# A change to a kernel

A Trainium2 kernel in raw Bass. Each change is traced through the code before it is run; then its result is given, and at the end why.

## The inputs

From the reference program:

~~~python
D_MODEL = 1024
BATCH = 1
SEQ = 128
DEPTH = 2
DEC_BATCH = 1
DEC_SEQ = 256
PAST_LEN = 128
GRID_W = 64
ROPE_BASE = 10000.0
N_HEADS = 8
N_KV_HEADS = 2
GROUPS = N_HEADS // N_KV_HEADS
HEAD_DIM = 64
WINDOW = 128
BLOCK = 128
Q_DIM = N_HEADS * HEAD_DIM
KV_DIM = N_KV_HEADS * HEAD_DIM
POOL_SIZES = (2, 4, 8, 16)
N_POOL_GROUPS = len(POOL_SIZES)
POOL_DIM = D_MODEL // 2
POOL_GROUP_DIM = POOL_DIM // N_POOL_GROUPS
IN_DIM = Q_DIM + 2 * KV_DIM + POOL_DIM
MIX_OUT = Q_DIM + POOL_DIM
CONV_DIM = D_MODEL
CONV_WIDTH = 31
N_KEYS = 128
N_EXPERTS = N_KEYS * N_KEYS
PEER_HEADS = 8
PEER_QDIM = 256
PEER_HALF = PEER_QDIM // 2
PEER_TOPK = 16
PEER_CHUNK = 128
N_ATTN_LAYERS = (DEPTH + 1) // 2
N_CONV_LAYERS = DEPTH // 2
EPS = 1e-6
NEG = -1e30
kernel_name = "hybrid_prefix_diffusion_step"
_drawn_inputs = setup_inputs
def setup_inputs(seed: int = 0) -> dict:
    key = jax.random.key(seed)
    ks = iter(jax.random.split(key, 40))
    nrm = lambda shape, s=1.0: jax.random.normal(next(ks), shape, jnp.float32) * s
    D = D_MODEL
    L, LA, LC = DEPTH, N_ATTN_LAYERS, N_CONV_LAYERS
    return {
        'x_prompt': nrm((BATCH, SEQ, D)),
        'x_sample': nrm((DEC_BATCH, DEC_SEQ, D)),
        'c': nrm((DEC_BATCH, D)),
        'cache_k': nrm((DEC_BATCH, LA, PAST_LEN, N_KV_HEADS, HEAD_DIM)),
        'cache_v': nrm((DEC_BATCH, LA, PAST_LEN, N_KV_HEADS, HEAD_DIM)),
        'c_ctx': nrm((D,)),
        'mod_w': nrm((L, D, 6 * D), 0.5 * D ** -0.5),
        'mod_b': nrm((L, 6 * D), 0.02),
        'norm_mix_g': 1.0 + nrm((L, D), 0.1),
        'norm_ffn_g': 1.0 + nrm((L, D), 0.1),
        'w_in': nrm((LA, D, IN_DIM), D ** -0.5),
        'attn_sink': nrm((LA, N_HEADS)),
        'w_pool': nrm((LA, N_POOL_GROUPS, POOL_GROUP_DIM, POOL_GROUP_DIM), POOL_GROUP_DIM ** -0.5),
        'pool_scale': 1.0 + nrm((LA, POOL_DIM), 0.1),
        'w_out': nrm((LA, MIX_OUT, D), MIX_OUT ** -0.5),
        'conv_w1': nrm((LC, D, 2 * CONV_DIM), D ** -0.5),
        'conv_b1': nrm((LC, 2 * CONV_DIM), 0.02),
        'conv_dw': nrm((LC, CONV_WIDTH, CONV_DIM), CONV_WIDTH ** -0.5),
        'conv_dw_b': nrm((LC, CONV_DIM), 0.02),
        'conv_ln_g': 1.0 + nrm((LC, CONV_DIM), 0.1),
        'conv_ln_b': nrm((LC, CONV_DIM), 0.02),
        'conv_w2': nrm((LC, CONV_DIM, D), CONV_DIM ** -0.5),
        'conv_b2': nrm((LC, D), 0.02),
        'peer_wq': nrm((L, D, PEER_HEADS * PEER_QDIM), D ** -0.5),
        'peer_keys': nrm((L, PEER_HEADS, 2, N_KEYS, PEER_HALF), PEER_HALF ** -0.5),
        'peer_u': nrm((L, N_EXPERTS, D), D ** -0.5),
        'peer_v': nrm((L, N_EXPERTS, D), 1.0),
        'final_norm_g': 1.0 + nrm((D,), 0.1),
    }
def setup_inputs(seed=0):
    import zlib
    import numpy as np
    out = dict(_drawn_inputs(seed))
    spreads = {}
    factors = {'attn_sink': 6.1,
     'conv_b1': 4.651,
     'conv_dw_b': 3.775,
     'conv_ln_b': 4.989,
     'conv_b2': 3.75}
    for name, (base, spread) in spreads.items():
        noise = np.random.default_rng([zlib.crc32(name.encode()), seed]).standard_normal(out[name].shape)
        drawn = base * np.exp(spread * noise) if base else spread * noise
        out[name] = __import__('jax').numpy.asarray(drawn.astype(out[name].dtype))
    for name, factor in factors.items():
        out[name] = (out[name] * factor).astype(out[name].dtype)
    return out
~~~

## The kernel

This version passes the check below. Parts that the changes do not touch are left out, as marked.

~~~python
from contextlib import ExitStack
import concourse.bass as bass
from concourse import mybir
import numpy as np
ALU = mybir.AluOpType
ACT = mybir.ActivationFunctionType
AX = mybir.AxisListType
F32 = mybir.dt.float32
F32R = mybir.dt.float32r
BF16 = mybir.dt.bfloat16
U32 = mybir.dt.uint32
P = 128
D = 1024
KC = D // P
# ... lines 15 to 18 left out
DEPTH = 2
EPS = 1e-6
NEG = -1e30
GRID_W = 64
# ... lines 23 to 31 left out
PAD = max(POOL_SIZES) // 2
POOL_W = PAD + CTX + PAD + LAT + PAD
CONV_WIDTH = 31
CPAD = CONV_WIDTH // 2
CONV_IN = CPAD + CTX + CPAD + LAT + CPAD
CONV_OUT = CONV_IN - 2 * CPAD
CONV_DVE = 6
N_KEYS = 128
PEER_HEADS = 8
HS = 2 * PEER_HEADS
TOPK = 16
LOWEST = -3.0e38
NS = CTX
ND = T - NS
# ... lines 46 to 52 left out
SPAN = 16
PIECE_AT = (1, 4, 7, 10)
PIECES = len(PIECE_AT)
A_PAIRS = 4
TURN = 2 * SPAN
TURNS = N_KEYS // TURN
HOTS = 2
SETS = CHUNK // TOK
SLOTS = PEER_HEADS * TOPK
# ... lines 62 to 70 left out
assert TAIL_STEPS * TAIL_EVERY == TAIL and PER_EIGHT * (TURN // 8) % UVBUFS == 0
WBUFS = 4
WORK = 16600
# ... lines 74 to 85 stand in the diff
_m = _r = 0
for _name, _count in SEGMENTS:
# ... lines 88 to 93 left out
def since(engine, semaphore, count):
    if isinstance(count, int) and count <= 0:
        return
    engine.wait_ge(semaphore, count)
def rounds(engine, count, body, peel=False):
    if peel:
        body(0)
    with engine.Fori(int(peel), count) as i:
        body(i)
def constants():
# ... lines 104 to 107 left out
    cols = (t % GRID_W).astype(np.float32)[None, :] * freqs[:, None]
    ang = np.concatenate([rows, rows, cols, cols, rows, rows, cols, cols], 0).astype(np.float32)
    turn = np.zeros((P, P), np.float32)
# ... lines 111 to 129 left out
def build(nc, io):
    ctx = ExitStack()
    with ctx:
        def sb(name, shape, dt=F32):
            return ctx.enter_context(nc.sbuf_tensor(name, shape, dt))
        def sem(name):
            return ctx.enter_context(nc.semaphore(name))
# ... lines 137 to 146 left out
        cvec = sb("cvec", [P, KC, 2])
        keys = sb("keys", [P, HS, N_KEYS])
        mod = sb("mod", [P, MOD_BLOCKS, 2])
        mod_b = sb("mod_b", [P, MOD_BLOCKS])
# ... lines 151 to 156 left out
        cvecs = sb("cvecs", [P, 4, KC])
        gb2 = sb("gb2", [P, KC, 2])
        turn = sb("turn", [P, P])
        ident = sb("ident", [P, P])
# ... lines 161 to 171 left out
        work = sb("work", [P, WORK])
        ps = ctx.enter_context(nc.psum_tensor("ps", [P, 8, 512], F32))
        PROJ = 0
        ACC = 2
# ... lines 176 to 188 left out
        oh2 = hots[:, 2 * D:3 * D].rearrange("p (b q k) -> p b q k", b=HOTS, k=P)
        oh1 = hots[:, 3 * D:4 * D].rearrange("p (b q k) -> p b q k", b=HOTS, k=P)
        diag = hots[:, 0:CONV_WIDTH * P].rearrange("p (j k) -> p j k", k=P)
# ... lines 192 to 197 stand in the diff
            if at is not None:
                place[0] = at
            n = int(np.prod(shape))
            v = work[:, place[0]:place[0] + n]
            place[0] += n
            assert place[0] <= WORK, place[0]
            names = "abcd"[:len(shape)]
            return v if len(shape) == 1 else v.rearrange(
                f"p ({' '.join(names)}) -> p {' '.join(names)}", **dict(zip(names, shape)))
# ... lines 207 to 213 left out
        qk_at = place[0]
        qk = region(5, T)
        turned = region(5, LAT)
        v_at = place[0]
        v_nat = region(NT, P)
        u_pad = region(NG, POOL_W)
        sums_at = place[0]
# ... lines 221 to 224 left out
        p_t = ((region(512), region(ROW - 512)),
               (ga[:, :, :].rearrange("p a t -> p (a t)")[:, D:D + 512], idle[:, ROW:ROW + ROW - 512]))
        sm = region(3, 5, 3)
# ... lines 228 to 240 stand in the diff
        vals = region(NT, HS, TOPK)
        key_us = region(NT, HS, TOPK)
        key_m = region(NT, HS, TOPK).bitcast(U32)
# ... lines 244 to 258 left out
        mod_late = region(MSLOTS, D, at=4096)
# ... lines 260 to 262 left out
        c_loaded = sem("c_loaded")
        mod_raw = [sem(f"mod_raw{j}") for j in range(MSLOTS)]
        raw_ready = [sem(f"raw_ready{j}") for j in range(RING)]
        consts_ready = sem("consts_ready")
        pads_ready = sem("pads_ready")
# ... lines 268 to 276 stand in the diff
        hi_ready = sem("hi_ready")
        lo_ready = sem("lo_ready")
# ... lines 279 to 307 left out
        s_done = sem("s_done")
        s_taken = sem("s_taken")
        a_stored = [sem(f"a_stored{j}") for j in range(2)]
# ... lines 311 to 325 left out
        rows_used = sem("rows_used")
# ... lines 327 to 338 left out
        conv_taken = sem("conv_taken")
# ... lines 340 to 347 left out
        def one(ap, n):
            return ap[bass.ds(n, 1)].rearrange("a p n -> (a p) n")
# ... lines 350 to 359 left out
        block = ctx.enter_context(nc.Block())
        @block.sync
        def _(sp):
            def conditioning():
                sp.dma_start(c_all, io["c"]).then_inc(c_loaded, 16)
            def mod_load(n):
                if n >= MSLOTS:
                    sp.wait_ge(mod_summed, 2 * (n - MSLOTS + 1))
                sp.dma_start(mod_w[:, n % MSLOTS, :], one(io["mod_w"], n)).then_inc(mod_raw[n % MSLOTS], 16)
            def load(name, n, m_mod):
                sp.dma_start(raw[:, m_mod % RING, :], one(io[name], n)).then_inc(raw_ready[m_mod % RING], 16)
            def stream(name, first, count, body):
                m0, r0 = M0[name] + first, R0[name] + first
                if count == body:
                    for j in range(body):
                        sp.wait_ge(lo_ready, r0 + j - RING + 1)
                        load(name, first + j, m0 + j)
                    return
                with sp.Fori(0, count // body) as i:
# ... lines 379 to 414 stand in the diff
            for m in range(RING):
                stream("out", RING + m, 1, 1)
                mod_load(n + m)
            for layer in range(DEPTH):
                stream(f"wq{layer}", 0, RING, RING)
                if layer == 0:
                    sp.wait_ge(mod_summed, 2 * MOD_EARLY)
                    sp.dma_start(keys[:, :, :], io["keys"][0]).then_inc(keys_loaded, 16)
                stream(f"wq{layer}", RING, HS - RING, 4)
                stream(f"u{layer}", 0, N_KEYS - SPAN, 4)
                for s in range(2):
                    sp.wait_ge(g_stored[s], 16 * (layer + 1) * (NCHUNK // 2))
                    sp.wait_ge(a_stored[s], 16 * (layer * (N_KEYS // 4) + A_PAIRS // 2))
                for n in range(PIECES):
                    stream(f"u{layer}", N_KEYS - SPAN + n * (SPAN // PIECES), SPAN // PIECES, SPAN // PIECES)
                    gates(0, 0, n)
                    sp.dma_start(a_in[:, 2 * n:2 * n + 2, :].rearrange("p a t -> p (a t)"),
                                 one(a_dram, n)).then_inc(a_loaded[n], 16)
                name, v0 = f"v{layer}", M0[f"v{layer}"]
                after = ["w1", None][layer]
# ... lines 435 to 445 stand in the diff
                            return
                        sp.wait_ge(block_done, i * TURN + (v0 + j + 1))
                        if not final or j < TURN - RING:
                            load(name, i * TURN + (j + RING), v0 + j)
                        else:
                            load(after, j - (TURN - RING), v0 + j)
# ... lines 452 to 477 stand in the diff
            sp.wait_ge(out_stored, 16 * KC // 2)
            sp.wait_ge(state_out, 32)
        @block.gpsimd
        def _(pool):
# ... lines 482 to 485 left out
            def low(r, m):
                pool.wait_ge(hi_ready, r + 1)
                nc.gpsimd.tensor_tensor(w_lo[:, m % RING, :], raw[:, m % RING, :],
                                        w_hi[:, m % RING, :].bitcast(F32), ALU.subtract).then_inc(lo_ready, 1)
# ... lines 490 to 510 left out
            def settle(ins):
                steps[0] += 1
                ins.then_inc(window_done, 1)
                pool.wait_ge(window_done, steps[0])
            tt = nc.gpsimd.tensor_tensor
            src, dst = u_pad, sum_a
# ... lines 517 to 552 left out
        def _(act):
            order = [0]
            def settle(ins):
                order[0] += 1
                ins.then_inc(act_order, 1)
                act.wait_ge(act_order, order[0])
            def high(i, step, m, wait_free=True):
                count = i * (16 * step // RING) + 16 * (m // RING + 1)
                act.wait_ge(raw_ready[m % RING], count)
                if wait_free:
                    act.wait_ge(block_done, i * step + (m - RING + 1))
                nc.scalar.activation(w_hi[:, m % RING, :], raw[:, m % RING, :], ACT.Copy).then_inc(hi_ready, 1)
            def ahead(i, step, m):
                if not any(M0[v] <= m + LEAD < M0[v] + N_KEYS for v in ("v0", "v1")):
                    high(i, step, m + LEAD, wait_free=m + LEAD >= RING)
            def projected(i, step, m):
                act.wait_ge(block_done, i * step + (m + 1))
            def conditioning(n):
                act.wait_ge(c_loaded, 16 * n)
                nc.scalar.activation(c_all, c_all, ACT.Silu).then_inc(c_ready, 1)
            act.wait_ge(consts_ready, 1)
# ... lines 574 to 579 stand in the diff
                nc.scalar.activation(unused[:, :], ones[:, 0:1], function)
# ... lines 581 to 586 left out
            def normalise(n):
                root(T)
# ... lines 589 to 597 stand in the diff
                for k in range(KC):
# ... lines 599 to 603 left out
            def high_operand(k):
# ... lines 605 to 611 stand in the diff
                        projected(i, 4, m0 + j)
                        for g, start, n in SEGS:
                            k = i * 4 + j
                            col = bass.ds(i * 4 + ((layer * 6 + part) * KC + j), 1)
# ... lines 616 to 621 left out
            def attention():
# ... lines 623 to 635 left out
                for c in range(10):
# ... lines 637 to 644 left out
                    src = ps[:, PROJ + (R0["in"] + c) % 2, :]
                    if c < 5:
                        last = nc.scalar.activation(qk[:, c, :], src[:, 0:T], ACT.Copy)
                    elif c < 9:
                        for g, start, n in SEGS:
                            at = PAD * (g + 1) + start
# ... lines 651 to 763 left out
            def experts(layer):
# ... lines 765 to 769 left out
                def weight(i, per, q):
                    at = bass.ds(i * per + q, 1)
# ... lines 772 to 780 left out
                def with_table(i):
                    for j in range(2 * SETS):
# ... lines 783 to 790 left out
                        nc.scalar.activation(
                            stage[:, s, :, tok:tok + TOK].rearrange("p k t -> p t k"),
                            ps[:, ACC, :].rearrange("p (t k) -> p t k", k=N_KEYS), ACT.Copy).then_inc(g_taken, 1)
# ... lines 794 to 799 left out
                rounds(act, GBLOCKS // (2 * SETS), with_table, peel=layer == 0)
                for j in range(TAIL):
                    plain(0, UBLOCKS + GBLOCKS + j, 1)
# ... lines 803 to 810 stand in the diff
                            act.wait_ge(w_ready, i * 8 + (layer * N_KEYS + j + 1))
                            n = j // 2
                            act.dma_start(a_in[:, 2 * n:2 * n + 2, :].rearrange("p a t -> p (a t)"),
                                          one(a_dram, i * A_PAIRS + (n + A_PAIRS))).then_inc(a_loaded[n], 16)
# ... lines 815 to 841 left out
        def _(dve):
            order = [0]
            def settle(ins):
                order[0] += 1
                ins.then_inc(dve_order, 1)
                dve.wait_ge(dve_order, order[0])
            tt = nc.vector.tensor_tensor
            ts = nc.vector.tensor_scalar
            stt = nc.vector.scalar_tensor_tensor
            def broad(ap, shape, *axes):
                for a in axes:
                    ap = ap.unsqueeze(a)
                return ap.broadcast_to(shape)
# ... lines 855 to 876 stand in the diff
                    layer, which = NORMS[n]
                    at = (layer * 6 + 3 * which + 1) * KC
                    last = stt(scales[:, n], mod[:, at:at + KC, :], 1.0, broad(gains[:, n, :], [P, KC, 2], 2),
                               ALU.add, ALU.mult)
                last.then_inc(scales_ready, 1)
# ... lines 882 to 895 left out
            def scale_of(bank, width):
                ts(stat[:, 0, 0:width], ps[:, bank, 0:width], 1.0 / D, EPS, ALU.mult, ALU.add).then_inc(var_ready, 1)
                inverse_root(roots[0], width)
                roots[0] += 1
            def normalise(n):
# ... lines 901 to 903 left out
                if n == 2 * DEPTH:
                    for k in range(KC):
# ... lines 906 to 919 stand in the diff
                        cols = slice(start, start + count)
                        last = stt(hf[:, k, cols], x[:, k, cols], scales[:, n, k, g:g + 1], r[:, cols], ALU.mult, ALU.mult)
                    last.then_inc(z_ready, 1)
                def low(k):
                    parts[0] += 1
                    dve.wait_ge(hi_part, parts[0])
                    for g, start, count in SEGS:
                        cols = slice(start, start + count)
# ... lines 928 to 931 left out
            def low_operand(k):
                parts[0] += 1
                dve.wait_ge(hi_part, parts[0])
                tt(h_lo[:, k, :], hf[:, k, :], h_hi[:, k, :].bitcast(F32), ALU.subtract).then_inc(operand_ready, 1)
            def square(k):
                tt(hf[:, k, :], x[:, k, :], x[:, k, :], ALU.mult).then_inc(sq_ready, 1)
            def residual(name, k):
                dve.wait_ge(proj_taken, R0[name] + k + 1)
# ... lines 940 to 947 stand in the diff
                    "p (c t) -> p c t", c=5)
                tt(turned, rot, broad(sin, [P, 5, LAT], 1), ALU.mult)
                settle(tt(qk[:, :, CTX:T], qk[:, :, CTX:T], broad(cos, [P, 5, LAT], 1), ALU.mult))
                tt(qk[:, :, CTX:T], qk[:, :, CTX:T], turned, ALU.add).then_inc(roped, 1)
                def late_mod(n):
                    block, k = LATE_MODS + n // MSLOTS * MSLOTS, n % MSLOTS
# ... lines 954 to 957 left out
                def front(n):
# ... lines 959 to 963 left out
                    bank = ACC + 2 * (n % 2)
# ... lines 965 to 1005 left out
            def convolution():
                def product(k):
                    dve.wait_ge(proj_taken, R0["w1"] + 2 * k + 1)
                    dve.wait_ge(block_done, M0["w1"] + 2 * k + 2)
                    for g, start, n in SEGS:
                        at = CPAD * (g + 1) + start
# ... lines 1012 to 1014 left out
                chunks = range(0, CONV_DVE)
                pending = [(n, k, j) for n, k in enumerate(chunks) for j in range(CONV_WIDTH)]
                def taps(count):
                    for n, k, j in pending[:count]:
                        src, w = a_pad[:, k, j:j + CONV_OUT], dw[:, k, j:j + 1]
# ... lines 1020 to 1032 left out
                        if j == CONV_WIDTH - 1:
                            dve.wait_ge(tap_done, (n + 1) * CONV_WIDTH)
                            tt(conv[:, k, :], tap_sum[0], odd[:, 0, :], ALU.add).then_inc(conv_ready, 1)
                    del pending[:count]
                dve.wait_ge(x_ready, KC)
                for k in range(KC):
                    product(k)
# ... lines 1040 to 1045 stand in the diff
                    tt(conv[:, k, :], conv[:, k, :], stat[:, 0, :], ALU.subtract).then_inc(centred, 1)
                dve.wait_ge(mean_done, 2)
                scale_of(ACC + 1, CONV_OUT)
# ... lines 1049 to 1054 stand in the diff
                dve.wait_ge(iota_ready, 2)
                key_u = key_us.bitcast(U32)
                half = PEER_HEADS // 2
                def candidates(t, part):
# ... lines 1059 to 1066 left out
                    at = [slice(h * TOPK, h * TOPK + 8) for h in range(half)]
# ... lines 1068 to 1180 left out
            def sweep(layer):
                base = layer * N_KEYS
                v0 = M0[f"v{layer}"]
                def turn(i, final, mods):
                    for j in range(TURN):
                        span, pair = j // SPAN, j // 2 % A_PAIRS
                        if j % 2 == 0:
                            dve.wait_ge(a_loaded[pair],
                                        i * (16 * TURN // (2 * A_PAIRS)) + 16 * (base // (2 * A_PAIRS) + j // (2 * A_PAIRS) + 1))
                        if j % SPAN == 0:
                            dve.wait_ge(g_loaded[span], i * (16 * PIECES) + 16 * PIECES * (layer * TURNS + 1))
                        dve.wait_ge(block_done, i * TURN + (v0 + j - WBUFS + 1))
                        tt(wf[:, j % WBUFS, :].rearrange("p (c t) -> p c t", t=CHUNK),
                           a_in[:, j % (2 * A_PAIRS), :].rearrange("p (c t) -> p c t", t=CHUNK),
                           g_in[span][:, :, (j % SPAN) * CHUNK:(j % SPAN + 1) * CHUNK], ALU.mult).then_inc(w_ready, 1)
# ... lines 1196 to 1227 stand in the diff
                                          ps[:, Y_SPARSE + half, :]).then_inc(y_taken[half], 1)
                for k in range(KC):
                    dve.wait_ge(y_turned, layer * KC + k + 1)
                    for g, start, n in SEGS:
                        cols = slice(start, start + n)
# ... lines 1233 to 1247 left out
        def _(pe):
            mm = nc.tensor.matmul
            pe.wait_ge(consts_ready, 1)
            operands = [0]
            def project(i, step, m, r, chunks=(), first=0):
                pe.wait_ge(lo_ready, i * step + (r + 1))
                if r >= 2:
                    pe.wait_ge(proj_taken, i * step + (r - 1))
                out, s = ps[:, PROJ + r % 2, 0:T - first], m % RING
                for n, k in enumerate(chunks or range(KC)):
                    if chunks:
                        operands[0] += 1
                        pe.wait_ge(operand_ready, operands[0])
                    cols = slice(k * P, (k + 1) * P)
                    mm(out, w_hi[:, s, cols], h_hi[:, k, first:], start=n == 0, stop=False)
                    mm(out, w_hi[:, s, cols], h_lo[:, k, first:], start=False, stop=False)
                    last = mm(out, w_lo[:, s, cols], h_hi[:, k, first:], start=False, stop=n == KC - 1)
                last.then_inc(block_done, 1)
            def project_pair(m, r):
# ... lines 1267 to 1269 left out
                for k in range(KC):
                    operands[0] += 1
                    pe.wait_ge(operand_ready, operands[0])
                    cols = slice(k * P, (k + 1) * P)
                    for b in range(2):
                        out, s = ps[:, PROJ + (r + b) % 2, 0:T], (m + b) % RING
                        mm(out, w_hi[:, s, cols], h_hi[:, k, :], start=k == 0, stop=False)
                        mm(out, w_hi[:, s, cols], h_lo[:, k, :], start=False, stop=False)
# ... lines 1278 to 1284 stand in the diff
                    project(0, 4, m + 1, r + 1)
                else:
# ... lines 1287 to 1296 stand in the diff
                last.then_inc(stat_ready, 1)
            def attention():
                def scores_of(n):
# ... lines 1300 to 1303 left out
                    bank = ACC + 2 * (n % 2)
# ... lines 1305 to 1373 left out
                    transposes_of(n)
                values_of(N_HEADS - 1)
# ... lines 1376 to 1382 stand in the diff
                    for j in range(CONV_WIDTH):
                        pe.wait_ge(diag_ready, c * CONV_WIDTH + j + 1)
                        last = mm(ps[:, ACC + 2 + c, 0:CONV_OUT], diag[:, j, :], a_pad[:, k, j:j + CONV_OUT],
                                  start=j == 0, stop=j == CONV_WIDTH - 1)
# ... lines 1387 to 1396 stand in the diff
                for k in range(KC):
# ... lines 1398 to 1403 stand in the diff
                pe.wait_ge(keys_loaded, 16 * (layer + 1))
                def queries(i):
                    def score(j):
# ... lines 1407 to 1413 left out
                        last.then_inc(s_done, 1)
# ... lines 1415 to 1427 left out
            def experts(layer):
# ... lines 1429 to 1480 left out
                for k in range(KC):
                    pe.wait_ge(y_taken[k // 4], NT * (layer + 1))
                    for t in range(NT):
# ... lines 1484 to 1506 stand in the diff
                experts(layer)
            column_sums(2 * DEPTH)
def laid_out(i):
    def chunks(w):
        rows, cols = w.shape
# ... lines 1512 to 1517 left out
    w_in = np.concatenate([q, w_in[:, 512:640], w_in[:, 768:], w_in[:, 640:768]], 1)
    w_out = i["w_out"][0]
# ... lines 1520 to 1525 stand in the diff
        "c": np.tile(np.stack([i["c_ctx"], i["c"][0]])[None], (P, 1, 1)),
        "mod_b": columns(i["mod_b"].reshape(DEPTH, 6, D)).reshape(P, MOD_BLOCKS),
        "gains": columns(gains),
        "sink": np.tile(i["attn_sink"][0][None, :], (P, 1)),
# ... lines 1530 to 1532 left out
        "cvecs": columns(np.stack([i["conv_dw_b"][0], i["conv_ln_g"][0], i["conv_ln_b"][0], i["conv_b2"][0]])),
        "w_pool": i["w_pool"][0].transpose(1, 0, 2),
# ... lines 1535 to 1542 stand in the diff
    for layer in range(DEPTH):
        a[f"wq{layer}"] = chunks(i["peer_wq"][layer])
# ... lines 1545 to 1550 left out
def kernel(**inputs):
# ... lines 1552 to 1555 left out
    io = {n: nc.dram_tensor(f"in_{n}", a.shape, mybir.dt.from_np(a.dtype), kind="ExternalInput").ap()
          for n, a in arrays.items()}
    for n, shape in OUTS.items():
        io[n] = nc.dram_tensor(f"out_{n}", shape, F32, kind="ExternalOutput").ap()
# ... lines 1560 to 1566 left out
~~~

## The check

Each version is built for the chip and then run in the instruction-level simulator with its race detector on. The run must end, and the outputs must be finite and agree with the reference within bounds. A version can fail by a data race, a semaphore race, a deadlock, NaN or inf, wrong values, a read of memory that it has not written, or a refusal by the build. The simulator fills memory that was never written with NaN and refuses most reads of bytes that still belong to an earlier tile.

## Change 1, to the kernel above

~~~diff
--- before.py
+++ after.py
@@ -74,12 +74,17 @@
 RING = 4
 LEAD = 2
 MOD_BLOCKS = DEPTH * 6 * KC
-SUM_BLOCKS = MOD_BLOCKS - KC
+PE_PARTS = (0, 1, 8, 9, 10)
+SUM_PARTS = (2, 3, 4, 5, 6, 7, 11)
+HEAD_CHUNKS = 2 * KC
+PSLOTS = 5
+CHUNKS_NORM, CHUNKS_W1, CHUNKS_MEAN, CHUNKS_W2 = range(0, 5), range(5, 12), range(12, 18), range(18, 24)
+SUM_BLOCKS = len(SUM_PARTS) * KC
 MSLOTS = 4
-MOD_EARLY = 4 * KC
-MOD_FIRST = KC
+MOD_EARLY = 3 * KC
 LATE_MODS = MOD_EARLY - 12
-MOD_ROUNDS = (SUM_BLOCKS - MOD_EARLY) // MSLOTS
+MOD_FROM = (MOD_EARLY, 6 * KC)
+MOD_ROUNDS = (3 * KC // MSLOTS, KC // MSLOTS)
 SEGMENTS = [("in", 10), ("out", 8), ("wq0", HS), ("u0", N_KEYS), ("v0", N_KEYS),
             ("w1", 16), ("w2", 8), ("wq1", HS), ("u1", N_KEYS), ("v1", N_KEYS)]
 M0, R0 = {}, {}
@@ -192,6 +197,7 @@
         mod_w = hots[:, :].rearrange("p (s d) -> p s d", s=MSLOTS)
         c_all = keys[:, :, :].rearrange("p a k -> p (a k)").rearrange("p (g d) -> p g d", g=2)
         a_out = ga[:, :, :].rearrange("p a t -> p (a t)")[:, 0:4 * ND].rearrange("p (a t) -> p a t", a=4)
+        c_ps = ps[:, 6:8, :].rearrange("p a b -> p (a b)")
         unread = ga[:, :, :].rearrange("p a t -> p (a t)")[:, 0:D].bitcast(BF16).rearrange("p (g d) -> p g d", g=2)
         place = [0]
         def region(*shape, at=None):
@@ -228,13 +234,13 @@
         pooled = region(NG, T)
         shift_w = [work[:, start + n * D:start + (n + 1) * D] for start, count in ((qk_at, 3), (sums_at, 5))
                    for n in range(count)]
-        shift_rows = work[0:2, sums_at + 5 * D:sums_at + 6 * D]
-        assert qk_at + 3 * D <= v_at and sums_at + 6 * D <= place[0]
+        assert qk_at + 3 * D <= v_at and sums_at + 5 * D <= place[0]
         a_pad = region(KC, CONV_IN, at=0)
         conv = region(KC, CONV_OUT)
         conv_sq = region(KC, CONV_OUT)
         glu = region(2, T)
         odd = region(2, CONV_OUT)
+        part_w = region(PSLOTS, D)
         tap_sum = (ps[:, 6, 0:CONV_OUT], ps[:, 7, 0:CONV_OUT])
         stage = region(2, N_KEYS, CHUNK, at=0)
         s_all = region(NT, HS, N_KEYS, at=0)
@@ -268,9 +274,9 @@
         iota_ready = sem("iota_ready")
         c_ready = sem("c_ready")
         shift_loaded = [sem(f"shift_loaded{k}") for k in range(KC)]
-        shift_summed = sem("shift_summed")
-        shift_copied = sem("shift_copied")
-        shift_done = sem("shift_done")
+        part_loaded = [sem(f"part_loaded{k}") for k in range(PSLOTS)]
+        part_done = sem("part_done")
+        parts_taken = sem("parts_taken")
         mod_summed = sem("mod_summed")
         mod_ready = sem("mod_ready")
         scales_ready = sem("scales_ready")
@@ -379,36 +385,41 @@
                     for j in range(body):
                         sp.wait_ge(lo_ready, i * body + (r0 + j - RING + 1))
                         load(name, i * body + (first + j), m0 + j)
+            def head_chunk(n):
+                since(sp, part_done, n - KC + 1)
+                sp.dma_start(shift_w[n % KC], one(io["part_w"], n)).then_inc(shift_loaded[n % KC], 16)
+            def part_chunk(n):
+                since(sp, part_done, HEAD_CHUNKS + n - PSLOTS + 1 if n >= PSLOTS else 0)
+                sp.dma_start(part_w[:, n % PSLOTS, :], one(io["part_w"], HEAD_CHUNKS + n)).then_inc(part_loaded[n % PSLOTS], 16)
             def gates(i, span, n):
                 rows = slice(n * NCHUNK // PIECES, (n + 1) * NCHUNK // PIECES)
                 sp.dma_start(g_in[span % 2][:, rows].unsqueeze(1),
                              g_spans[:, bass.ds(i * 2 + span, 1), rows]).then_inc(g_loaded[span % 2], 16)
-            def mod_load_late(k):
-                sp.dma_start(mod_late[:, k, :], one(io["mod_w"], MOD_EARLY + k)).then_inc(mod_raw[k], 16)
+            def mod_load_late(layer, k):
+                sp.dma_start(mod_late[:, k, :], one(io["mod_w"], MOD_FROM[layer] + k)).then_inc(mod_raw[k], 16)
             for dst, src in ((x[:, :, :], io["x"]), (mod_b[:, :], io["mod_b"]), (gains[:, :, :], io["gains"]),
                              (ident[:, :], io["c_ident"]), (cvec[:, :, :], io["c_cols"])):
                 sp.dma_start(dst, src).then_inc(first_loaded, 16)
+            for n in range(KC):
+                if n % 4 == 3:
+                    load("in", n // 4, n // 4)
+                head_chunk(n)
+            for n in range(KC, HEAD_CHUNKS):
+                head_chunk(n)
             conditioning()
-            for k in range(KC):
-                if k % 4 == 3:
-                    load("in", k // 4, k // 4)
-                sp.dma_start(shift_w[k], one(io["shift_w"], k)).then_inc(shift_loaded[k], 16)
-                mod_load(k)
+            for n in range(MSLOTS):
+                mod_load(n)
             load("in", 2, 2)
             load("in", 3, 3)
             for dst, src in small:
                 sp.dma_start(dst, src).then_inc(small_loaded, 16)
-            n = MOD_FIRST
+            n = MSLOTS
             for m in range(RING, 10):
                 for _ in range(2):
                     mod_load(n)
                     n += 1
                 stream("in", m, 1, 1)
-            for m in range(RING):
-                if n < MOD_EARLY - 8:
-                    mod_load(n)
-                    n += 1
-                stream("out", m, 1, 1)
+            stream("out", 0, RING, RING)
             while n < MOD_EARLY - 4:
                 mod_load(n)
                 n += 1
@@ -435,11 +446,10 @@
                 stream(name, 0, RING, RING)
                 for s in range(2):
                     sp.wait_ge(a_stored[s], 16 * (layer + 1) * (N_KEYS // 4))
-                if layer == 0:
-                    sp.wait_ge(s_done, HS)
-                    conditioning()
-                    for k in range(MSLOTS):
-                        mod_load_late(k)
+                sp.wait_ge(s_done, (layer + 1) * HS)
+                conditioning()
+                for k in range(MSLOTS):
+                    mod_load_late(layer, k)
                 def turn(i, final, mods):
                     for j in range(TURN):
                         if final and j >= TURN - RING and not after:
@@ -452,26 +462,39 @@
                         span, at = j // SPAN, j % SPAN
                         if at in PIECE_AT and not (final and span):
                             gates(i, span + 1, PIECE_AT.index(at))
-                        if j // 8 in mods and j % 2:
-                            sp.wait_ge(mod_summed, i * TURN + (2 * MOD_EARLY - 8 + j + 1))
-                            k = j % 8 // 2
+                        if span in mods and j % 4 == 3:
+                            k = at // 4
+                            sp.wait_ge(mod_summed, i * (4 * MSLOTS) + 2 * (MOD_FROM[layer] + (span - 1) * MSLOTS + k + 1))
                             sp.dma_start(mod_late[:, k, :],
-                                         one(io["mod_w"], i * (TURN // 8 * MSLOTS) + (MOD_EARLY + j // 8 * MSLOTS + k))
+                                         one(io["mod_w"], i * (2 * MSLOTS) + (MOD_FROM[layer] + span * MSLOTS + k))
                                          ).then_inc(mod_raw[k], 16)
+                assert MOD_ROUNDS == (2 * (TURNS - 1), 2)
+                turn(0, False, (1,))
+                with sp.Fori(1, TURNS - 1) as i:
+                    turn(i, False, () if layer else (0, 1))
+                turn(TURNS - 1, True, ())
                 if layer == 0:
-                    turn(0, False, range(1, 4))
-                    with sp.Fori(1, TURNS - 1) as i:
-                        turn(i, False, range(4))
-                    turn(TURNS - 1, True, range(MOD_ROUNDS - 4 * (TURNS - 1)))
-                else:
-                    with sp.Fori(0, TURNS - 1) as i:
-                        turn(i, False, ())
-                    turn(TURNS - 1, True, ())
-                if layer == 0:
-                    sp.wait_ge(mod_summed, 2 * SUM_BLOCKS)
+                    sp.wait_ge(mod_summed, 2 * MOD_FROM[1])
                     sp.dma_start(keys[:, :, :], io["keys"][1]).then_inc(keys_loaded, 16)
-                    stream("w1", RING, 16 - RING, 4)
-                    stream("w2", 0, 8, 4)
+                    sp.wait_ge(rows_used, SLOTS)
+                    for n in CHUNKS_NORM:
+                        part_chunk(n)
+                    stream("w1", RING, 2, 2)
+                    for n in range(5, 10):
+                        part_chunk(n)
+                        stream("w1", n + 1, 1, 1)
+                    for n in range(10, 15):
+                        stream("w1", n + 1, 1, 1)
+                        part_chunk(n)
+                    for n in range(15, 17):
+                        part_chunk(n)
+                    stream("w2", 0, RING, RING)
+                    for n in range(17, 22):
+                        part_chunk(n)
+                    stream("w2", RING, 2, 2)
+                    for n in range(22, 24):
+                        part_chunk(n)
+                    stream("w2", RING + 2, 2, 2)
             for k in range(0, KC, 2):
                 sp.wait_ge(out_ready, k + 2)
                 sp.dma_start(io["y"][:, k:k + 2], hf[:, k:k + 2, :]).then_inc(out_stored, 16)
@@ -574,6 +597,9 @@
             act.wait_ge(first_loaded, 5 * 16)
             nc.scalar.activation(ident_r[:, :], ident[:, :], ACT.Copy).then_inc(identr_ready, 1)
             nc.scalar.activation(cvec[:, :, :], cvec[:, :, :], ACT.Silu).then_inc(c_ready, 1)
+            act.wait_ge(c_loaded, 16)
+            nc.scalar.activation(c_ps, c_all[:, 0, :], ACT.Silu).then_inc(c_ready, 1)
+            act.wait_ge(c_ready, 2)
             conditioning(1)
             roots = [0]
             def preload(function):
@@ -589,9 +615,6 @@
                 if n == 0:
                     for m in range(LEAD):
                         high(0, 0, m, wait_free=False)
-                    act.wait_ge(shift_summed, 1)
-                    nc.scalar.activation(shift_rows, ps[0:2, ACC + 2:ACC + 4, :].rearrange("p a b -> p (a b)"),
-                                         ACT.Copy).then_inc(shift_copied, 1)
                 if n == 2 * DEPTH:
                     return
                 layer, which = NORMS[n]
@@ -605,7 +628,10 @@
                 nc.scalar.activation(h_hi[:, k, :], hf[:, k, :], ACT.Copy).then_inc(hi_part, 1)
             def gated(name, layer, part):
                 m0 = M0[name]
-                act.wait_ge(mod_ready, [MOD_EARLY - 2 * KC, SUM_BLOCKS][layer] // MSLOTS)
+                if layer == 0:
+                    act.wait_ge(mod_ready, KC // MSLOTS)
+                else:
+                    act.wait_ge(parts_taken, 1)
                 with act.Fori(0, 2) as i:
                     for j in range(4):
                         ahead(i, 4, m0 + j)
@@ -803,8 +829,7 @@
                     if j % TAIL_EVERY == TAIL_EVERY - 1:
                         weight(0, 0, TABLE_STEPS + j // TAIL_EVERY)
                 v0 = M0[f"v{layer}"]
-                if layer == 0:
-                    conditioning(2)
+                conditioning(2 + layer)
                 def beside(i, last):
                     for j in range(8):
                         if j % 2 and not last:
@@ -855,22 +880,23 @@
             nc.vector.memset(ones[:, :], 1.0).then_inc(consts_ready, 1)
             nc.vector.memset(u_pad, 0.0).then_inc(pads_ready, 1)
             dve.wait_ge(first_loaded, 5 * 16)
-            def mod_group(i, step, block, k, g, ring=mod_w):
+            def mod_group(i, step, block, k, g, ring=mod_w, first=None):
                 if k == 0 and g == 0:
                     since(dve, mod_ready, i * (step // MSLOTS) + block // MSLOTS)
                 if g == 0:
                     dve.wait_ge(mod_raw[k], i * (16 * step // MSLOTS) + 16 * (block // MSLOTS + 1))
                 since(dve, mod_summed, i * (2 * step) + (2 * (block + k) + g - 1))
-                nc.vector.tensor_tensor_reduce(unread[:, g, :], ring[:, k, :], c_all[:, g, :], 1.0, 0.0,
+                nc.vector.tensor_tensor_reduce(unread[:, g, :], ring[:, k, :],
+                                               c_all[:, g, :] if g or first is None else first, 1.0, 0.0,
                                                ALU.mult, ALU.add, accum_out=sums[:, k, g:g + 1]).then_inc(mod_summed, 1)
-            def mod_bias(i, step, block):
+            def mod_bias(i, step, block, skipped=2 * KC):
                 dve.wait_ge(mod_summed, i * (2 * step) + (2 * (block + MSLOTS)))
-                at = bass.ds(i * step + (block + KC), MSLOTS)
+                at = bass.ds(i * step + (block + skipped), MSLOTS)
                 tt(mod[:, at, :], sums[:, :, :], broad(mod_b[:, at], [P, MSLOTS, 2], 2), ALU.add).then_inc(mod_ready, 1)
             def mod_four(i):
                 for k in range(MSLOTS):
                     for g in range(2):
-                        mod_group(i, MSLOTS, 0, k, g)
+                        mod_group(i, MSLOTS, 0, k, g, first=c_ps)
                 mod_bias(i, MSLOTS, 0)
             def mod_scales(norms):
                 for n in norms:
@@ -906,14 +932,11 @@
                         stt(hf[:, k, :], x[:, k, :], gains[:, n, k:k + 1], r, ALU.mult, ALU.mult).then_inc(out_ready, 1)
                     return
                 if n == 0:
-                    dve.wait_ge(c_ready, 2)
-                    rounds(dve, MOD_FIRST // MSLOTS, mod_four, peel=True)
-                    dve.wait_ge(mod_ready, MOD_FIRST // MSLOTS)
+                    dve.wait_ge(part_done, HEAD_CHUNKS)
+                    settle(tt(mod[:, 0:2 * KC, :], ps[:, ACC + 1, 0:4 * KC].rearrange("p (a b) -> p a b", b=2),
+                              broad(mod_b[:, 0:2 * KC], [P, 2 * KC, 2], 2), ALU.add))
                     mod_scales([0])
-                    dve.wait_ge(shift_done, 1)
-                    settle(tt(mod[:, 0:KC, :], ps[:, ACC + 1, 0:2 * KC].rearrange("p (a b) -> p a b", b=2),
-                              broad(mod_b[:, 0:KC], [P, KC, 2], 2), ALU.add))
-                dve.wait_ge(scales_ready, min(n, 2) + 1)
+                dve.wait_ge(scales_ready, n + 1)
                 layer, which = NORMS[n]
                 def scaled(k):
                     for g, start, count in SEGS:
@@ -940,8 +963,8 @@
                 settle(tt(x[:, k, :], x[:, k, :], hf[:, k, :], ALU.add))
                 square(k)
             def attention():
-                with dve.Fori(MOD_FIRST // MSLOTS, LATE_MODS // MSLOTS) as i:
-                    mod_four(i)
+                dve.wait_ge(c_ready, 3)
+                rounds(dve, LATE_MODS // MSLOTS, mod_four, peel=True)
                 dve.wait_ge(small_loaded, 16 * len(small))
                 dve.wait_ge(turn_done, 1)
                 rot = ps[:, ACC:ACC + 3, :].rearrange("p a b -> p (a b)")[:, 0:5 * LAT].rearrange(
@@ -1040,6 +1063,11 @@
                     if k >= 0:
                         taps(12)
                 taps(len(pending))
+                dve.wait_ge(part_done, HEAD_CHUNKS + KC)
+                at = slice((6 + 2) * KC, (6 + 3) * KC)
+                settle(tt(mod[:, at, :], ps[:, ACC + 1, 0:2 * KC].rearrange("p (a b) -> p a b", b=2),
+                          broad(mod_b[:, at], [P, KC, 2], 2), ALU.add))
+                tt(gb2[:, :, :], mod[:, at, :], broad(cvecs[:, 3, :], [P, KC, 2], 2), ALU.mult).then_inc(parts_taken, 1)
                 dve.wait_ge(mean_done, 1)
                 settle(ts(stat[:, 0, :], ps[:, ACC, 0:CONV_OUT], 1.0 / D, None, ALU.mult))
                 for k in range(KC):
@@ -1049,6 +1077,14 @@
                 def scaled(k):
                     tt(conv[:, k, :], conv[:, k, :], stat[:, 2, :], ALU.mult).then_inc(z_ready, 1)
                 pipelined(scaled, low_operand)
+                dve.wait_ge(part_done, HEAD_CHUNKS + 3 * KC)
+                for at, src in ((6 + 3, ps[:, ACC, CONV_OUT + 1:CONV_OUT + 1 + 2 * KC]), (6 + 4, ps[:, ACC + 2, 0:2 * KC])):
+                    cols = slice(at * KC, (at + 1) * KC)
+                    last = tt(mod[:, cols, :], src.rearrange("p (a b) -> p a b", b=2), broad(mod_b[:, cols], [P, KC, 2], 2),
+                              ALU.add)
+                    last.then_inc(parts_taken, 1)
+                dve.wait_ge(parts_taken, 3)
+                mod_scales([3])
                 for k in range(KC):
                     residual("w2", k)
             def top_keys(layer):
@@ -1196,32 +1232,31 @@
                         if j % 8 in SLOT_AT:
                             step(layer, i, PER_EIGHT * (TURN // 8),
                                  TABLE_STEPS + TAIL_STEPS + j // 8 * PER_EIGHT + SLOT_AT.index(j % 8))
-                        if j // 8 in mods:
-                            if layer == 0 and isinstance(i, int) and i == 0 and j == 8:
-                                dve.wait_ge(c_ready, 3)
+                        if span in mods and j % 2:
+                            if isinstance(i, int) and i == 0 and j == SPAN + 1:
+                                dve.wait_ge(c_ready, 4 + layer)
                                 for s in range(2):
-                                    dve.wait_ge(a_stored[s], 16 * (N_KEYS // 4))
-                            block = MOD_EARLY - MSLOTS + j // 8 * MSLOTS
-                            mod_group(i, TURN // 8 * MSLOTS, block, j % 8 // 2, j % 2, mod_late)
-                            if j % 8 == 7:
-                                mod_bias(i, TURN // 8 * MSLOTS, block)
+                                    dve.wait_ge(a_stored[s], 16 * (layer + 1) * (N_KEYS // 4))
+                            block = MOD_FROM[layer] + (span - 1) * MSLOTS
+                            mod_group(i, 2 * MSLOTS, block, j % SPAN // 4, j % 4 // 2, mod_late)
+                            if j % SPAN == SPAN - 1:
+                                mod_bias(i, 2 * MSLOTS, block, (2 + 3 * layer) * KC)
                         if final and layer == 0 and j == SPAN + 8:
                             dve.wait_ge(w_ready, N_KEYS - SPAN)
                             settle(nc.vector.memset(a_pad, 0.0))
+                turn(0, False, (1,))
                 if layer == 0:
-                    turn(0, False, range(1, 4))
                     with dve.Fori(1, TURNS - 1) as i:
-                        turn(i, False, range(4))
-                    turn(TURNS - 1, True, range(MOD_ROUNDS + 1 - 4 * (TURNS - 1)))
+                        turn(i, False, (0, 1))
+                    turn(TURNS - 1, True, (0,))
                 else:
-                    with dve.Fori(0, TURNS) as i:
+                    turn(1, False, (0,))
+                    with dve.Fori(2, TURNS) as i:
                         turn(i, False, ())
                 add_row(layer, 0, 0, SLOTS - 1)
+                dve.wait_ge(mod_ready, (MOD_FROM[layer] // MSLOTS) + MOD_ROUNDS[layer])
                 if layer == 0:
-                    dve.wait_ge(mod_ready, SUM_BLOCKS // MSLOTS)
-                    at = (6 + 2) * KC
-                    settle(tt(gb2[:, :, :], mod[:, at:at + KC, :], broad(cvecs[:, 3, :], [P, KC, 2], 2), ALU.mult))
-                    mod_scales([2, 3])
+                    mod_scales([2])
                 dve.wait_ge(rows_used, (layer + 1) * SLOTS)
                 for half in range(2):
                     nc.vector.tensor_copy(y_rows[:, 0, half * 512:(half + 1) * 512],
@@ -1278,7 +1313,7 @@
                         last = mm(out, w_lo[:, s, cols], h_hi[:, k, :], start=False, stop=k == KC - 1)
                         if k == KC - 1:
                             last.then_inc(block_done, 1)
-            def blocks(name, chunks=()):
+            def blocks(name, chunks=(), beside=()):
                 m, r = M0[name], R0[name]
                 if chunks:
                     project(0, 4, m, r, chunks)
@@ -1287,10 +1322,18 @@
                     project_pair(m, r)
                 for j in range(2, 4):
                     project(0, 4, m + j, r + j)
+                if beside:
+                    for j in range(4, dict(SEGMENTS)[name]):
+                        project(0, 4, m + j, r + j)
+                        if j - 6 in range(len(beside)):
+                            part_chunks(beside[j - 6:j - 5])
+                    return
                 with pe.Fori(1, dict(SEGMENTS)[name] // 4) as i:
                     for j in range(4):
                         project(i, 4, m + j, r + j)
             def column_sums(n):
+                if n == 3:
+                    pe.wait_ge(parts_taken, 3)
                 for k in range(KC):
                     pe.wait_ge(sq_ready, n * KC + k + 1)
                     last = mm(ps[:, ACC, 0:T], ones[:, :], hf[:, k, :], start=k == 0, stop=k == KC - 1)
@@ -1376,7 +1419,8 @@
                 pe.wait_ge(att_taken, PAIRS - 1)
                 blocks("out", [*range(PAIRS, KC), *range(PAIRS)])
             def convolution():
-                blocks("w1")
+                part_chunks(CHUNKS_NORM)
+                blocks("w1", beside=CHUNKS_W1)
                 for c in range(KC - CONV_DVE):
                     k = CONV_DVE + c
                     pe.wait_ge(proj_taken, R0["w1"] + 2 * k + 2)
@@ -1387,10 +1431,10 @@
                         if j < CONV_WIDTH - 1:
                             last.then_inc(diag_used, 1)
                     last.then_inc(conv_done, 1)
+                pe.wait_ge(conv_taken, KC - CONV_DVE)
+                part_chunks(CHUNKS_MEAN)
                 for n, k in enumerate([*range(CONV_DVE, KC), *range(CONV_DVE)]):
-                    if k >= CONV_DVE:
-                        pe.wait_ge(conv_taken, k - CONV_DVE + 1)
-                    else:
+                    if k < CONV_DVE:
                         pe.wait_ge(conv_ready, k + 1)
                     last = mm(ps[:, ACC, 0:CONV_OUT], ones[:, :], conv[:, k, :], start=n == 0, stop=n == KC - 1)
                 last.then_inc(mean_done, 1)
@@ -1398,6 +1442,7 @@
                     pe.wait_ge(csq_ready, k + 1)
                     last = mm(ps[:, ACC + 1, 0:CONV_OUT], ones[:, :], conv_sq[:, k, :], start=k == 0, stop=k == KC - 1)
                 last.then_inc(mean_done, 1)
+                part_chunks(CHUNKS_W2)
                 blocks("w2")
             def scores(layer):
                 m0, r0 = M0[f"wq{layer}"], R0[f"wq{layer}"]
@@ -1484,23 +1529,25 @@
                         last = nc.tensor.transpose(ps[:, Y_BANK[k], t * P:(t + 1) * P], y_rows[:, t, k * P:(k + 1) * P],
                                                    ident[:, :])
                     last.then_inc(y_turned, 1)
-            def first_shift():
+            def part_sums(w, bank, col, k):
+                for o in range(KC):
+                    last = mm(ps[:, bank, col + 2 * o:col + 2 * o + 2], w[:, o * P:(o + 1) * P], cvec[:, k, :],
+                              start=k == 0 and o == 0, stop=k == KC - 1 and o == KC - 1)
+                last.then_inc(part_done, 1)
+            def first_parts():
                 pe.wait_ge(c_ready, 1)
-                for k in range(KC):
-                    pe.wait_ge(shift_loaded[k], 16)
-                    for half in range(2):
-                        last = mm(ps[0:2, ACC + 2 + half, :], cvec[:, k, :], shift_w[k][:, half * 512:(half + 1) * 512],
-                                  start=k == 0, stop=k == KC - 1)
-                last.then_inc(shift_summed, 1)
-                pe.wait_ge(shift_copied, 1)
-                for k in range(KC):
-                    last = mm(ps[:, ACC + 1, 2 * k:2 * k + 2], shift_rows[:, k * P:(k + 1) * P], ident[0:2, 0:2],
-                              start=True, stop=True)
-                last.then_inc(shift_done, 1)
+                for n in range(HEAD_CHUNKS):
+                    pe.wait_ge(shift_loaded[n % KC], 16 * (n // KC + 1))
+                    part_sums(shift_w[n % KC], ACC + 1, n // KC * 2 * KC, n % KC)
+            def part_chunks(chunks):
+                for n in chunks:
+                    pe.wait_ge(part_loaded[n % PSLOTS], 16 * (n // PSLOTS + 1))
+                    bank, col = ((ACC + 1, 0), (ACC, CONV_OUT + 1), (ACC + 2, 0))[n // KC]
+                    part_sums(part_w[:, n % PSLOTS, :], bank, col, n % KC)
             for layer in range(DEPTH):
                 column_sums(2 * layer)
                 if layer == 0:
-                    first_shift()
+                    first_parts()
                 [attention, convolution][layer]()
                 column_sums(2 * layer + 1)
                 scores(layer)
@@ -1520,6 +1567,8 @@
     w_out = np.concatenate([w_out[:512].reshape(N_HEADS, HEAD_DIM, D)[heads].reshape(512, D), w_out[512:]], 0)
     w1 = i["conv_w1"][0].reshape(D, 2, KC, P)[:, ::-1].transpose(0, 2, 1, 3).reshape(D, 2 * D)
     x = np.concatenate([i["x_prompt"][0], i["x_sample"][0]], 0)
+    mod_rows = i["mod_w"].transpose(0, 2, 1).reshape(DEPTH * 6, KC, P, D)
+    mod_cols = i["mod_w"].reshape(DEPTH, KC, P, 6, D).transpose(0, 3, 1, 2, 4).reshape(DEPTH * 6, KC, P, D)
     gains = np.stack([i["norm_mix_g"][0], i["norm_ffn_g"][0], i["norm_mix_g"][1], i["norm_ffn_g"][1], i["final_norm_g"]])
     a = {
         "x": x.T.reshape(KC, P, T).transpose(1, 0, 2),
@@ -1535,8 +1584,8 @@
         "cache_k": i["cache_k"][0, 0].reshape(PAST, P).T,
         "cache_v": i["cache_v"][0, 0].reshape(PAST, P),
         "keys": i["peer_keys"].reshape(DEPTH, HS, N_KEYS, P).transpose(0, 3, 1, 2),
-        "mod_w": i["mod_w"].transpose(0, 2, 1).reshape(MOD_BLOCKS, P, D)[KC:],
-        "shift_w": i["mod_w"][0, :, :D].reshape(KC, P, D),
+        "mod_w": np.concatenate([mod_rows[n] for n in SUM_PARTS]),
+        "part_w": np.concatenate([mod_cols[n] for n in PE_PARTS]),
         "c_cols": columns(np.stack([i["c_ctx"], i["c"][0]])).transpose(0, 2, 1),
         "in": chunks(w_in), "out": chunks(w_out), "w1": chunks(w1), "w2": chunks(i["conv_w2"][0]),
     }
~~~

### Trace

1. Hunks in diff order.
   - Constants: `MOD_EARLY` 24, `LATE_MODS` 12, `MOD_FROM` (24, 48), `MOD_ROUNDS` (6, 2). Parts 0, 1, 8, 9, 10 move to PE, seven parts stay on DVE.
   - Buffers: `c_ps` is PSUM banks 6 and 7; `shift_rows` goes; `part_w` (5 x 1024) is added after `odd`. Semaphores `part_loaded`, `part_done`, `parts_taken` are new.
   - SP: `head_chunk`, `part_chunk`, `mod_load_late(layer, k)`, reordered head loads, new turn mods, interleaved w1/w2 streams.
   - ACT: writes `c_ps`, drops the shift copy, new waits in `gated`, `conditioning(2 + layer)`.
   - DVE: `first=c_ps`, `skipped`, head read of ACC+1, part reads in the convolution, sweep mods in both layers.
   - PE: `beside`, `part_sums`, `first_parts`, `part_chunks`, moved `conv_taken` wait, `parts_taken` wait in `column_sums`.
   - Host: `part_w` and `mod_w` rebuilt.

2. Space. `a_pad` 8*429 = 3432, `conv` 3192 -> 6624, `conv_sq` -> 9816, `glu` 768 -> 10584, `odd` 798 -> 11382, `part_w` 5120 -> 16502 against `WORK` 16600. The margin is 98 elements, 392 bytes, and the region's assert holds.

3. Are part indices consistent? `SUM_PARTS` 2..7 are summed blocks 0..47, going to mod blocks 16..63 by `skipped=2*KC`. Part 11 is blocks 48..55, going to 88..95 by `(2 + 3 * layer) * KC` = 40. PE: head gives parts 0, 1; later chunks 0-7 give 8, 8-15 give 9, 16-23 give 10. DVE writes at `6 + 2`, `6 + 3`, `6 + 4`. All twelve are covered. `mod_cols` yields [part, k, p, D], matching `w[:, o*P:(o+1)*P]` contracted with `cvec[:, k, :]`.

4. PSUM written-bits. `start=k == 0 and o == 0` clears a whole bank's bits once; o = 1..7 at k = 0 find clear bits and overwrite, and later k add. The Trainium skill's PSUM page says a first matmul clears bits and not data, over the full 2 KiB bank. Head chunk 8 thus clears bits for finished columns 0..15 only, leaving their values. In bank ACC, chunks 8..15 (columns 400..415) finish before the mean matmul starts there, and between chunks 11 and 12 the printed matmuls go to PROJ and ACC+2+c. The mean writes 0..398, so the sums survive.

5. Head deadlock? SP loads chunks 0..7 freely; chunk 8 waits `part_done` 1, chunk 15 waits 8. PE needs `c_ready` 1, incremented by the cvec Silu before `act.wait_ge(c_loaded, 16)`. `conditioning()` follows chunk 15, so ACT stalls there, but PE's chunks do not need it. `column_sums(0)` needs `sq_ready`, whose printed producer is DVE's `square`; the initial call is not printed. No printed cycle.

6. Conditioning. ACT writes `c_ps`, then `act.wait_ge(c_ready, 2)` before Silu overwrites `c_all`; DVE waits 3. `c_ps` is 1024 fp32, exactly two banks, written in 4-byte elements. `tensor_tensor_reduce` then has one PSUM tensor input, which the Trainium skill's PSUM page allows. Later reloads give `c_ready` 4 and 5, and DVE waits `4 + layer`.

7. Can PE overwrite banks 6 and 7 while `mod_four` reads them? Scores start at bank 2 or 4, and the rotation uses 2..4. The banks of pooling and values are not printed, so this stays undecided; `late_mod`'s body is also omitted.

8. Early mods. SP loads 0..3, then 4..15 between `in` blocks; load 15 waits `mod_summed` 24, which is exactly the twelve blocks of `rounds(dve, 3, mod_four, peel=True)`. Those rounds need no later `in` block. Loads 16..23 wait 26..40, left to the late sums. `keys` waits 48, the last early sum.

9. Layer 0 sweep. DVE turn 0 span 1 sums 24..27; turn 1 sums 28 and 32; turn 2 sums 36 and 40; turn 3 span 0 sums 44..47. SP turn 0 loads 28+k after `mod_summed` 2*(24+k+1); turn 1 span 0 waits 16 + 2*(20+k+1) = 2*(28+k+1) and loads 32+k; turn 2 ends at 47. `mod_raw[k]` for block 24 wants 16*7 after six early rounds. For each k, j%4 = 1 and 3 give both g. `mod_ready` ends at 12, as awaited.

10. Layer 1. SP preloads 48..51, and in turn 0 loads 52..55. DVE sums 48 in turn 0 and 52 in `turn(1, False, (0,))`: 8 + 44 = 52. `mod_raw` wants 16*13 and 16*14; `mod_ready` reaches 14. `c_all` is overwritten only after `s_done` 2*HS, and `unread` waits the final `a_stored`.

11. SP against PE for part chunks. PE does 0..4, then after w1 block j (6..12) chunk j-1. SP order is 0-4, blocks 4, 5, then chunk 5/block 6 up to chunk 9/block 10, then block 11/chunk 10 up to block 15/chunk 14. Chunk 5 waits 17 (chunk 0); chunk 10 waits 22 (chunk 5, after block 6, already loaded); chunk 14 waits chunk 9, after block 10. Chunks 15, 16 wait chunks 10, 11. W2 blocks 0..3 precede chunk 17, which waits chunk 12; PE does that after `conv_taken` 2, needing no later load. Chunk 21 waits 16, and 17 is loaded. Chunk 23 waits 18, which PE reaches with 18..21 resident. No cycle appears.

12. Bank lifetimes in the convolution. ACC+1: DVE settles its read of 0..15 before any `centred`; the later conv_sq sum overwrites ACC+1 and waits `csq_ready`. The ACT line between `centred` and `csq_ready` is omitted, but the squares follow centring as the names and order indicate. ACC+2: chunk 16 follows `conv_taken` 2, covering both evacuated diag banks. ACC 400.. and ACC+2 are read after `part_done` 40, and `column_sums(3)` waits `parts_taken` 3.

13. `parts_taken`: gb2 gives 1, the two loop adds give 2 and 3. `gated` for w2 waits 1, which follows the settled mod 8 write. `mod_scales([3])` waits 3. `scales_ready` becomes 3 after the sweep and 4 here, matching `n + 1` for n = 2, 3.

14. Does `part_w` (11382..16502) overwrite live sweep data? SP first waits `rows_used` 128. DVE's last `add_row` follows all turns, so its g_in and a_in reads precede that count. Where `y_rows` lives is not printed, so its overlap cannot be formed.

15. Weighing: no printed line fails. The riskiest new access is the DMA into `part_w` over sweep storage, held for DVE's accesses by `sp.wait_ge(rows_used, SLOTS)`; next is `c_ps` in banks 6 and 7, held for its write by `dve.wait_ge(c_ready, 3)`. Remaining doubt lies in omitted bank and address choices, where a data race would be the likeliest failure. The forecast is a pass.

Verdict before the run: it passes the check (chance of passing: 77 in 100).

### Result

The version passed the check. It also gave the right result on a Trainium2 chip.

## Why change 1 passed

A near version read memory that it had not written, or went out of bounds:

~~~text
RuntimeError: Attempt to read data for sbuf tensor mod (id: 18) accessed memory that's uninitialized
~~~

From that version to this one:

~~~diff
--- before.py
+++ after.py
@@ -890,7 +890,7 @@
                                                c_all[:, g, :] if g or first is None else first, 1.0, 0.0,
                                                ALU.mult, ALU.add, accum_out=sums[:, k, g:g + 1]).then_inc(mod_summed, 1)
-            def mod_bias(i, step, block):
+            def mod_bias(i, step, block, skipped=2 * KC):
                 dve.wait_ge(mod_summed, i * (2 * step) + (2 * (block + MSLOTS)))
-                at = bass.ds(i * step + (block + SUM_PARTS[block // KC] * KC - block // KC * KC), MSLOTS)
+                at = bass.ds(i * step + (block + skipped), MSLOTS)
                 tt(mod[:, at, :], sums[:, :, :], broad(mod_b[:, at], [P, MSLOTS, 2], 2), ALU.add).then_inc(mod_ready, 1)
             def mod_four(i):
@@ -1241,5 +1241,5 @@
                             mod_group(i, 2 * MSLOTS, block, j % SPAN // 4, j % 4 // 2, mod_late)
                             if j % SPAN == SPAN - 1:
-                                mod_bias(i, 2 * MSLOTS, block)
+                                mod_bias(i, 2 * MSLOTS, block, (2 + 3 * layer) * KC)
                         if final and layer == 0 and j == SPAN + 8:
                             dve.wait_ge(w_ready, N_KEYS - SPAN)
~~~

The riskiest spot is a Python index inside an unrolled turn. `mod_bias` gets `block` without the turn's offset; `i * step` is added separately. In layer 1's `turn(1, False, (0,))`, `block = MOD_FROM[layer] + (span - 1) * MSLOTS` is 48 - 4 = 44, and `i * step` is 8, so the real summed block is 52, the second half of part 11.

The near version looked the part up from `block` alone: 44 // 8 = 5, `SUM_PARTS[5]` = 7, shift 56 - 40 = 16, destination 8 + 44 + 16 = 68. Mod blocks 68..71 were overwritten and 92..95 stayed unwritten, which fits the message on `mod`. It gives no columns, so the reader is likely the layer 1 gate after the sweep, in lines left out.

Here the call passes `(2 + 3 * layer) * KC`, which is 40: 8 + 44 + 40 = 92. Turn 0 gives 48 + 40 = 88, so 88..95 are filled. In layer 0 both forms shift by 16: block 20 gives part 4 and 32 - 16, block 24 gives part 5 and 40 - 24.

The deciding rule comes from the code: a shift looked up from the block number must use the full block number, offset included, where the Python part alone can fall in a part with another shift; the message confirms the unwritten read.

The trace in hindsight. The forecast was right. Steps 3 and 10 decided it: step 3 takes part 11 to 88..95 by a shift of 40, and step 10 has turn 1 sum 52 as "8 + 44 = 52"; together they close the near version's fault, though step 15 ranks `part_w` and `c_ps` as riskier. One slip without effect stands in step 1: part 0 does not move to PE, since the removed `first_shift` already summed it there. Steps 5, 7, 12, 13 and 14 rested partly on left-out lines: DVE's first square, the pooling and value banks, the csq producer, `NORMS`, and where `y_rows` lives. The pass settles those doubts for the simulator, and the chip run gave the right result.

To carry over. When a block index is split into a Python part plus a turn offset, and a table lookup or floor division uses only the Python part, evaluate it for every unrolled turn and check that all destination blocks get written.
